# A change to a kernel

A Trainium2 kernel in raw Bass. Each change is traced through the code before it is run; then its result is given, and at the end why.

## The inputs

From the reference program:

~~~python
D_MODEL = 1024
BATCH = 1
SEQ = 512
DEPTH = 1
HEAD_DIM = 64
DIFF_HEADS = 4
DIFF_VDIM = 2 * HEAD_DIM
DIFF_WIDTH = DIFF_HEADS * DIFF_VDIM
DIL_HEADS = 4
DIL_WIDTH = DIL_HEADS * HEAD_DIM
DIL_WINDOWS = (128, 512, 2048)
DIL_DILATIONS = (1, 4, 16)
DIL_NKEYS = DIL_WINDOWS[0] // DIL_DILATIONS[0] + 1
MEM_HEADS = 4
MEM_WIDTH = MEM_HEADS * HEAD_DIM
N_MEM = 256
D_MIX = DIFF_WIDTH + DIL_WIDTH + MEM_WIDTH
C_DIFF_Q = 0
C_DIFF_K = C_DIFF_Q + DIFF_WIDTH
C_DIFF_V = C_DIFF_K + DIFF_WIDTH
C_DIL_Q = C_DIFF_V + DIFF_WIDTH
C_DIL_K = C_DIL_Q + DIL_WIDTH
C_DIL_V = C_DIL_K + DIL_WIDTH
C_MEM_Q = C_DIL_V + DIL_WIDTH
D_IN = C_MEM_Q + MEM_WIDTH
Q_BLOCK = 128
DIL_Q_BLOCK = 64
N_EXPERTS = 32
TOP_K = 4
D_FF = D_MODEL
SWIGLU_ALPHA = 1.702
SWIGLU_LIMIT = 7.0
MOE_BLOCK = 256
NORM_EPS = 1e-5
kernel_name = "hymba_diff_dilated_mem_moe_block"
_drawn_inputs = setup_inputs
def setup_inputs(seed: int = 0) -> dict:
    key = jax.random.key(seed)
    ks = jax.random.split(key, 18)
    f32 = jnp.float32
    def nrm(k, shape, scale):
        return jax.random.normal(k, shape, f32) * scale
    return {
        "x": nrm(ks[0], (BATCH, SEQ, D_MODEL), 1.0),
        "mem": nrm(ks[1], (BATCH, N_MEM, D_MODEL), 1.0),
        "attn_norm_g": 1.0 + nrm(ks[2], (DEPTH, D_MODEL), 0.02),
        "mem_norm_g": 1.0 + nrm(ks[3], (DEPTH, D_MODEL), 0.02),
        "w_in": nrm(ks[4], (DEPTH, D_MODEL, D_IN), D_MODEL ** -0.5),
        "diff_lambda_qk": nrm(ks[5], (DEPTH, 4, HEAD_DIM), 0.1),
        "diff_subln_g": 1.0 + nrm(ks[6], (DEPTH, DIFF_VDIM), 0.02),
        "w_mem_kv": nrm(ks[7], (DEPTH, D_MODEL, 2 * MEM_WIDTH), D_MODEL ** -0.5),
        "w_out": nrm(ks[8], (DEPTH, D_MIX, D_MODEL), D_MIX ** -0.5),
        "ffn_norm_g": 1.0 + nrm(ks[9], (DEPTH, D_MODEL), 0.02),
        "w_router": nrm(ks[10], (DEPTH, D_MODEL, N_EXPERTS), D_MODEL ** -0.5),
        "b_router": nrm(ks[11], (DEPTH, N_EXPERTS), 0.01),
        "w_gate_up": nrm(ks[12], (DEPTH, N_EXPERTS, D_MODEL, 2 * D_FF), D_MODEL ** -0.5),
        "b_gate_up": nrm(ks[13], (DEPTH, N_EXPERTS, 2 * D_FF), 0.01),
        "w_down": nrm(ks[14], (DEPTH, N_EXPERTS, D_FF, D_MODEL), D_FF ** -0.5),
        "b_down": nrm(ks[15], (DEPTH, N_EXPERTS, D_MODEL), 0.01),
        "final_norm_g": 1.0 + nrm(ks[16], (D_MODEL,), 0.02),
    }
def setup_inputs(seed=0):
    import zlib
    import numpy as np
    out = dict(_drawn_inputs(seed))
    spreads = {}
    factors = {'mem_norm_g': 6.366,
     'b_gate_up': 23.871,
     'b_down': 27.567,
     'final_norm_g': 8.171,
     'diff_lambda_qk': 3.029,
     'diff_subln_g': 6.07,
     'ffn_norm_g': 3.053,
     'b_router': 4.22}
    for name, (base, spread) in spreads.items():
        noise = np.random.default_rng([zlib.crc32(name.encode()), seed]).standard_normal(out[name].shape)
        drawn = base * np.exp(spread * noise) if base else spread * noise
        out[name] = __import__('jax').numpy.asarray(drawn.astype(out[name].dtype))
    for name, factor in factors.items():
        out[name] = (out[name] * factor).astype(out[name].dtype)
    return out
~~~

## The kernel

This version passes the check below. Parts that the changes do not touch are left out, as marked.

~~~python
import math
from contextlib import ExitStack
import numpy as np
import concourse.bass as bass
from concourse import mybir
F32 = mybir.dt.float32
F32R = mybir.dt.float32r
I32 = mybir.dt.int32
U32 = mybir.dt.uint32
ALU = mybir.AluOpType
ACT = mybir.ActivationFunctionType
AX_X = mybir.AxisListType.X
P = 128
D = 1024
KT = D // P
# ... lines 16 to 18 left out
DH = 64
HEADS = 4
DIL = ((128, 1), (512, 4), (2048, 16))
E = 32
TOPK = 4
# ... lines 24 to 29 stand in the diff
NEG = -1e30
UC = 512
HALF = KT // 2 * UC
PHASE_A_UNITS = 8
MAX_BLOCKS = 48
MAX_LOOPS = 46
# ... lines 36 to 75 left out
def hymba_layer(nc, x, mem, attn_norm_g, mem_norm_g, w_in, diff_lambda_qk, diff_subln_g, w_mem_kv,
# ... lines 77 to 87 left out
    gu_dram = w_gate_up[0].rearrange("e (k p) n -> e p k n", p=P)
    dn_dram = w_down[0].rearrange("e (k p) n -> e p k n", p=P)
    with ExitStack() as ctx:
        def sb(name, shape, dt):
            return ctx.enter_context(nc.sbuf_tensor(name, shape, dt))
        def sem(name):
            return ctx.enter_context(nc.semaphore(name))
        raw = sb("raw", [P, 6, HALF], F32)
        w_hi = sb("w_hi", [P, 4, HALF], F32R)
        w_lo = sb("w_lo", [P, 4, HALF], F32R)
        R = sb("turned", [P, 2 * KT * S], F32R)
        F = sb("arena", [P, 15360], F32)
        cst = sb("cst", [P, N_CONST], F32)
        gains = sb("gains", [P, 3 * KT + 1], F32)
# ... lines 102 to 108 stand in the diff
        iota = cst[:, C_IOTA:C_IOTA + P]
        g_attn, g_mem, g_ffn = (gains[:, i * KT:(i + 1) * KT] for i in range(3))
# ... lines 111 to 113 left out
        xr = F[:, 0:4096].rearrange("p (t d) -> p t d", t=NT)
# ... lines 115 to 121 left out
        mem_k = F[:, 8704:9216].rearrange("p (t n) -> p t n", t=2)
        pos = F[:, 9216:13312].rearrange("p (h u) -> p h u", h=8)
        probs = F[:, 13312:15360].rearrange("p (i j s) -> p i j s", i=2, j=2)
        diff_v = raw[:, 4, :].rearrange("p (t n) -> p t n", t=NT)
        pt = raw[:, 5, 0:1024].rearrange("p (i s) -> p i s", i=2)
# ... lines 127 to 132 stand in the diff
            at[0] += n
            assert at[0] <= 12288
            return F[:, at[0] - n:at[0]]
# ... lines 136 to 163 left out
        exp_i = tabs[:, 6, :].bitcast(I32)
        loops_i = tabs[:, 7, 0:1].bitcast(I32)
        idx_gather = F[:, 15000:15001].bitcast(I32)
        idx_scatter = F[:, 15001:15002].bitcast(I32)
        bias_in = F[0:2 * E, 0:3 * FF]
# ... lines 169 to 176 stand in the diff
        bias = R[:, 4 * D:7 * D]
        pick = R[:, 7 * D:7 * D + P]
        pick_y = R[:, 7 * D + P:7 * D + 2 * P]
        gains_turned, gains_ready = sem("gains_turned"), sem("gains_ready")
        const_in, gains_in, mem_in, x_in, pos_in, lam_in_s = (
            sem(n) for n in ("const_in", "gains_in", "mem_in", "x_in", "pos_in", "lam_in_s"))
        raw_in = [sem(f"raw_in{i}") for i in range(6)]
        hi_ready, lo_ready, half_used = sem("hi_ready"), sem("lo_ready"), sem("half_used")
        dve_seq = sem("dve_seq")
        squares = sem("squares")
        normed = sem("normed")
        turn_in, turn_hi, turn_lo = sem("turn_in"), sem("turn_hi"), sem("turn_lo")
        proj_in, proj_out = sem("proj_in"), sem("proj_out")
        lam_dots, lam_exp, lam_ready = sem("lam_dots"), sem("lam_exp"), sem("lam_ready")
        sc_ready, max_done, exp_done, prob_ready = (
            sem(n) for n in ("sc_ready", "max_done", "exp_done", "prob_ready"))
        pt_in, pt_out, mix_lo, pv_done, out_done = (
# ... lines 194 to 200 stand in the diff
        chosen_ready, rank_in, hot_ready, tab_in, tab_ready = (
            sem(n) for n in ("chosen_ready", "rank_in", "hot_ready", "tab_in", "tab_ready"))
        bias_in_s, bias_ready = sem("bias_in_s"), sem("bias_ready")
        idx_ready, h_in, y_sent, x1_sent = (sem(n) for n in ("idx_ready", "h_in", "y_sent", "x1_sent"))
# ... lines 205 to 212 stand in the diff
        tasks = attention_tasks()
        real = {t: i for i, t in enumerate(t for t in tasks if t and t[0] != "mix")}
# ... lines 215 to 229 left out
        TILES = [(0, MEM, True, 0, 0), (0, MEM, True, P, 0), (0, MEM, False, MEM, 0), (0, MEM, False, MEM, P)]
# ... lines 231 to 236 left out
        TILES = [t + (all(other[0] != t[0] for other in TILES[n + 1:]),) for n, t in enumerate(TILES)]
# ... lines 238 to 249 left out
        def wait_tile(eng, n):
            if TILES[n][5]:
# ... lines 252 to 261 stand in the diff
            sp.dma_start(mr, mem_rows).then_inc(mem_in, 16)
            sp.dma_start(cst[:, :], const).then_inc(const_in, 16)
            for i, g in enumerate((attn_norm_g, mem_norm_g, ffn_norm_g)):
                sp.dma_start(gain_rows[i * KT:(i + 1) * KT, :], g.rearrange("o (k p) -> (o k) p", p=P)).then_inc(gains_in, 16)
            sp.dma_start(gain_rows[3 * KT:, :], diff_subln_g).then_inc(gains_in, 16)
            def first_phase(half):
                u, k0 = half // 2, half % 2 * (KT // 2)
                sp.dma_start(raw[:, half % 4, :].rearrange("p (k n) -> p k n", k=KT // 2),
                             phase_a[u][:, k0:k0 + KT // 2, :]).then_inc(raw_in[half % 4], 16)
            first_phase(0)
            first_phase(1)
            sp.dma_start(xr, x_rows).then_inc(x_in, 16)
            for half in range(2, 2 * PHASE_A_UNITS):
                if half >= 4:
                    sp.wait_ge(lo_ready, half - 3)
                first_phase(half)
                if half == 3:
# ... lines 279 to 332 stand in the diff
            for t in range(NT):
                sp.wait_ge(fin_out, t + 1)
                sp.dma_start(out_rows[:, t, :], xr[:, t, :]).then_inc(out_sent, 16)
            sp.wait_ge(rows_out, 16 * NT)
            sp.wait_ge(out_sent, 16 * NT)
        @block.gpsimd
        def _(pool):
            pool.dma_start(lam_in, diff_lambda_qk.to_broadcast([P, 4, DH])).then_inc(lam_in_s, 16)
# ... lines 341 to 346 stand in the diff
            for i in range(2):
                pool.dma_start(F[i * E:(i + 1) * E, 0:2 * FF], b_gate_up[0]).then_inc(bias_in_s, 16)
                pool.dma_start(F[i * E:(i + 1) * E, 2 * FF:3 * FF], b_down[0]).then_inc(bias_in_s, 16)
            pool.wait_ge(tab_ready, 1)
            pool.wait_ge(rows_out, 16 * NT)
            pool.dma_start(g_final, final_norm_g.unsqueeze(0).to_broadcast([P, D])).then_inc(gf_in, 16)
            loops = pool.value_load(loops_i[0:1, :], min_val=E - 1, max_val=MAX_LOOPS)
            def gather(column, n):
                n = n if isinstance(n, int) else pool.snap(n)
                pool.tensor_copy(idx_gather, tok_i[:, column]).then_inc(idx_ready, 1)
                pool.wait_ge(idx_ready, n)
                pool.sem_inc(gather_go, 1)
# ... lines 359 to 367 stand in the diff
                pool.tensor_copy(idx_scatter, sum_row_i[:, bass.ds(b, 1)]).then_inc(idx_ready, 1)
                pool.wait_ge(idx_ready, copied)
                pool.wait_ge(y_free, rows)
                pool.sem_inc(scatter_go, 1)
# ... lines 372 to 381 stand in the diff
        @block.scalar
        def _(a):
            def hi(half, slot, raw_ap, raw_sem, value):
                a.wait_ge(raw_sem, value)
                if not isinstance(half, int) or half >= 4:
                    a.wait_ge(half_used, half - 3)
# ... lines 388 to 398 stand in the diff
            a.wait_ge(mem_in, 16)
            for t in range(2):
# ... lines 401 to 406 left out
            for k in range(KT):
                a.wait_ge(turn_in, k + 1)
                a.activation(act_hi[:, k, 0:MEM], psum[k][:, 0:MEM], ACT.Copy,
                             scale=g_mem[:, k:k + 1]).then_inc(turn_hi, 1)
# ... lines 411 to 439 left out
            for i in range(STEPS):
# ... lines 441 to 460 left out
                if is_real(t):
# ... lines 462 to 465 left out
                    if t[0] == "mem":
                        if r >= 2:
                            a.wait_ge(pt_in, turned_index(r - 2) + 1)
                        a.activation(probs[:, r % 2, 0, 0:n], psum[2 * (r % 2)][:, 0:n], ACT.Exp,
                                     bias=st[:, 2:3], scale=SCALE, accum_out=st[:, 4:5]).then_inc(exp_done, 1)
                    else:
                        branches = 2 if t[0] == "diff" else 1
                        for j in range(branches):
                            ins = a.activation(probs[:, r % 2, j, 0:n], probs[:, r % 2, j, 0:n], ACT.Exp,
                                               bias=st[:, 2 + j:3 + j], accum_out=st[:, 4 + j:5 + j])
# ... lines 476 to 480 left out
            for t in range(NT):
                for q in range(2):
                    i = 2 * t + q
                    a.wait_ge(ht_in, i + 1)
                    if t >= 2:
# ... lines 486 to 510 stand in the diff
                a.wait_ge(y_sent, sent)
                for c in range(2):
                    ins = a.activation(y_row[:, c * 512:(c + 1) * 512], psum[4 + c][:, :], ACT.Copy,
                                       scale=gate_t[:, column])
                ins.then_inc(y_free, 1)
            a.wait_ge(tab_ready, 1)
            a.sem_inc(y_free, 1)
# ... lines 518 to 586 stand in the diff
                mean_square(xr[:, t, :], t)
        @block.vector
        def _(v):
            seq = [0]
            def link(ins):
                seq[0] += 1
                ins.then_inc(dve_seq, 1)
                v.wait_ge(dve_seq, seq[0])
            def rsqrt(n):
# ... lines 596 to 599 left out
                for _ in range(3):
                    link(v.scalar_tensor_tensor(out=t1, in0=y, scalar=-0.5, in1=y, op0=ALU.mult, op1=ALU.mult))
                    link(v.tensor_tensor(t2, t1, ms, ALU.mult))
                    link(v.scalar_tensor_tensor(out=y, in0=t2, scalar=1.5, in1=y, op0=ALU.add, op1=ALU.mult))
            def lo(half, slot, raw_ap):
                v.wait_ge(hi_ready, half + 1)
                v.tensor_tensor(w_lo[:, slot, :], raw_ap, w_hi[:, slot, :].bitcast(F32),
# ... lines 607 to 615 stand in the diff
            v.wait_ge(gains_ready, 1)
            v.wait_ge(squares, 2)
            rsqrt(2)
            for t in range(2):
                v.tensor_scalar(mr[:, t, :], mr[:, t, :], nrm[:, 1, t:t + 1], None, ALU.mult).then_inc(normed, 1)
# ... lines 621 to 724 left out
            for i in range(ALL_STEPS):
# ... lines 726 to 731 left out
                if task(i - LAG_V) is not None:
                    finish(task(i - LAG_V))
# ... lines 734 to 751 stand in the diff
                                 top_f[:, :, 0:TOPK].unsqueeze(3).to_broadcast([P, NT, TOPK, E]), ALU.is_equal))
            link(v.tensor_tensor(chosen, picked[:, :, 0, :], picked[:, :, 1, :], ALU.add))
# ... lines 754 to 760 stand in the diff
            for j in (2, 3):
                link(v.scalar_tensor_tensor(out=n_blk, in0=count, scalar=float(P * j), in1=n_blk,
                                            op0=ALU.is_gt, op1=ALU.add))
# ... lines 764 to 795 left out
            pairs = NT * TOPK
# ... lines 797 to 805 left out
            for i in range(4):
                v.tensor_tensor(lane_hot[:, 4 * i:4 * i + 4, :], iota.unsqueeze(1).to_broadcast([P, 4, P]),
                                loc_f[:, 4 * i:4 * i + 4].unsqueeze(2).to_broadcast([P, 4, P]),
                                ALU.is_equal).then_inc(hot_ready, 1)
# ... lines 810 to 815 stand in the diff
            v.wait_ge(tab_in, 1)
            link(v.tensor_copy(tok_f, psum[1][:, 0:MAX_BLOCKS]))
            link(v.tensor_copy(gate_t, psum[1][:, MAX_BLOCKS:2 * MAX_BLOCKS]))
            link(v.tensor_scalar(idle_f, tok_f, 0.0, cst[:, C_IDLE:C_IDLE + 1], ALU.is_equal, ALU.mult))
            link(v.scalar_tensor_tensor(out=tok_f, in0=tok_f, scalar=-1.0, in1=idle_f, op0=ALU.add, op1=ALU.add))
            link(v.tensor_copy(sum_row_i, tok_f))
            link(v.tensor_scalar(tok_f, tok_f, float(S - 1), None, ALU.min))
            v.tensor_copy(tok_i, tok_f).then_inc(tab_ready, 1)
# ... lines 824 to 835 stand in the diff
                                ha[:, 4 * q:4 * q + 4, :].bitcast(F32), ALU.subtract).then_inc(alo_ready, 1)
# ... lines 837 to 938 stand in the diff
            for t in range(NT):
                v.scalar_tensor_tensor(out=xr[:, t, :], in0=xr[:, t, :], scalar=nrm[:, 1, t:t + 1], in1=g_final,
                                       op0=ALU.mult, op1=ALU.mult).then_inc(fin_out, 1)
        @block.tensor
        def _(pe):
            def three(bank, a, b, first=False, last=False):
                pe.matmul(bank, a[0], b[0], start=first, stop=False)
                pe.matmul(bank, a[0], b[1], start=False, stop=False)
                return pe.matmul(bank, a[1], b[0], start=False, stop=last)
            def w_part(slot, c0, c1):
                return w_hi[:, slot, c0:c1], w_lo[:, slot, c0:c1]
            def project(n, part=None):
                u, width, turned_out, c0, s0, is_last = TILES[n]
                bank = psum[proj_bank(n)][:, 0:width]
                for k in range(KT) if part is None else range(part * (KT // 2), (part + 1) * (KT // 2)):
                    half = 2 * u + k // 4
                    at0 = k % 4 * UC + c0
# ... lines 956 to 1065 left out
                                        start=kb == 0, stop=kb == nb - 1)
                    ins.then_inc(pv_done, 1)
# ... lines 1068 to 1074 stand in the diff
                    i = 2 * t + q
                    if i >= 4:
# ... lines 1077 to 1086 left out
            for t in range(NT):
                bank = psum[0][:, t * E:(t + 1) * E]
# ... lines 1089 to 1094 left out
            for i in range(NT * TOPK):
                if i % 4 == 0:
                    pe.wait_ge(hot_ready, i // 4 + 1)
                ins = pe.matmul(psum[1][:, 0:2 * MAX_BLOCKS], lane_hot[:, i, :],
# ... lines 1099 to 1136 stand in the diff
                pe.wait_ge(pick_y_ready, b + 1)
                for c in range(2):
# ... lines 1139 to 1188 stand in the diff
    import concourse.bacc as bacc
    from concourse.bass_utils import run_bass_kernel_spmd
# ... lines 1191 to 1202 left out
~~~

## The check

Each version is built for the chip and then run in the instruction-level simulator with its race detector on. The run must end, and the outputs must be finite and agree with the reference within bounds. A version can fail by a data race, a semaphore race, a deadlock, NaN or inf, wrong values, a read of memory that it has not written, or a refusal by the build. The simulator fills memory that was never written with NaN and refuses most reads of bytes that still belong to an earlier tile.

## Change 1, to the kernel above

~~~diff
--- before.py
+++ after.py
@@ -24,6 +24,7 @@
 FF = 1024
 LIMIT = 7.0
 ALPHA = 1.702
+SIG_LIMIT = 1.0 / (1.0 + math.exp(-ALPHA * LIMIT))
 EPS = 1e-5
 LAM_INIT = 0.8 - 0.6 * math.exp(-0.3 * 0)
 SCALE = DH ** -0.5
@@ -102,7 +103,9 @@
         stat = sb("stat", [P, 8, 8], F32)
         nrm = sb("nrm", [P, 4, 16], F32)
         lamw = sb("lamw", [P, 8], F32)
-        psum = [ctx.enter_context(nc.psum_tensor(f"bank{i}", [P, 512], F32)) for i in range(8)]
+        gu_psum = ctx.enter_context(nc.psum_tensor("gu_bank", [P, 4 * 512], F32))
+        psum = [gu_psum[:, i * 512:(i + 1) * 512] for i in range(4)]
+        psum += [ctx.enter_context(nc.psum_tensor(f"bank{i}", [P, 512], F32))[:, :] for i in range(4, 8)]
         ident = cst[:, C_IDENT:C_IDENT + P]
         tri = cst[:, C_TRI:C_TRI + P]
         ones = cst[:, C_ONES:C_ONES + P]
@@ -127,6 +130,7 @@
         mix = raw[:, 5, 1024:2048].rearrange("p (i n) -> p i n", i=2)
         xn = F[:, 4096:8192].rearrange("p (t d) -> p t d", t=NT)
         hT = F[:, 8192:10240].rearrange("p (i k s) -> p i k s", i=2, k=KT)
+        g_row = F[:, 12288:13312]
         w_rt = F[:, 10240:10496].rearrange("p (k e) -> p k e", k=KT)
         at = [10496]
         def small(n):
@@ -169,8 +173,7 @@
         h_row = F[:, 4096:5120]
         act = F[:, 5120:6144]
         y_row = F[:, 6144:7168]
-        gate_c, up_c, prod_c, sig_c = (F[:, 7168 + 512 * i:7680 + 512 * i].rearrange("p (i n) -> p i n", i=2)
-                                       for i in range(4))
+        up_t, sig_t = F[:, 7168:8192], F[:, 8192:9216]
         g_final = F[:, 9728:10752]
         hx, lx = (R[:, i * D:(i + 1) * D].rearrange("p (k s) -> p k s", k=KT) for i in (0, 1))
         ha, la = (R[:, i * D:(i + 1) * D].rearrange("p (k s) -> p k s", k=KT) for i in (2, 3))
@@ -194,7 +197,7 @@
             sem(n) for n in ("pt_in", "pt_out", "mix_lo", "pv_done", "out_done"))
         x_again, wo_done, x1_ready = sem("x_again"), sem("wo_done"), sem("x1_ready")
         rows_out = sem("rows_out")
-        router_in, router_g = sem("router_in"), sem("router_g")
+        router_in, g_row_in = sem("router_in"), sem("g_row_in")
         ht_in, ht_out, lg_in, lg_out = sem("ht_in"), sem("ht_out"), sem("lg_in"), sem("lg_out")
         top_ready, gates_e = sem("top_ready"), sem("gates_e")
         gather_go, scatter_go = sem("gather_go"), sem("scatter_go")
@@ -205,8 +208,8 @@
         xtp_done, xhi_ready, xlo_ready = sem("xtp_done"), sem("xhi_ready"), sem("xlo_ready")
         atp_done, ahi_ready, alo_ready = sem("atp_done"), sem("ahi_ready"), sem("alo_ready")
         pick_ready, pick_y_ready, ybias_done = sem("pick_ready"), sem("pick_y_ready"), sem("ybias_done")
-        gu_done, gu_free, gate_ready, sig_ready, prod_ready, act_ready = (
-            sem(n) for n in ("gu_done", "gu_free", "gate_ready", "sig_ready", "prod_ready", "act_ready"))
+        gu_done, up_ready, prod_ready, sig_ready, act_ready = (
+            sem(n) for n in ("gu_done", "up_ready", "prod_ready", "sig_ready", "act_ready"))
         y_free = sem("y_free")
         gf_in, fin_in, fin_out = sem("gf_in"), [sem(f"fin_in{t}") for t in range(NT)], sem("fin_out")
         out_sent = sem("out_sent")
@@ -252,10 +255,9 @@
                 eng.wait_ge(half_used, 2 * TILES[n][0] + 2)
             else:
                 eng.wait_ge(proj_in, sum(not t[5] for t in TILES[:n + 1]))
-        def raw_slot(m, h):
-            return (2 * m + h) % 6
-        def raw_value(m, h):
-            return 16 * ((4 if raw_slot(m, h) < 4 else 0) + (2 * m + h) // 6 + 1)
+        GU, DN = KT, KT // 2
+        def raw_value(i):
+            return 16 * ((4 if i % 6 < 4 else 0) + i // 6 + 1)
         block = ctx.enter_context(nc.Block())
         @block.sync
         def _(sp):
@@ -279,54 +281,42 @@
                     sp.dma_start(pos, postab.rearrange("h p u -> p h u")).then_inc(pos_in, 16)
             sp.wait_ge(pt_in, turned[("mix", 0, NT - 1)] + 1)
             sp.dma_start(xr, x_rows).then_inc(x_again, 16)
-            def gate_up(e, c, m, b=None):
-                for h in range(2):
-                    if b is not None or 2 * m + h >= 6:
-                        sp.wait_ge(lo_ready, 11 + 2 * m + h if b is None else b * 12 + (11 + 2 * m + h))
-                    sp.dma_start(raw[:, raw_slot(m, h), :].rearrange("p (k n) -> p k n", k=KT // 2),
-                                 gu_dram[bass.ds(e, 1), :, h * (KT // 2):(h + 1) * (KT // 2), c * UC:(c + 1) * UC]
-                                 .rearrange("e p k n -> p (e k) n")).then_inc(raw_in[raw_slot(m, h)], 16)
-            def down(e, c, m, b=None):
-                for h in range(2):
-                    sp.wait_ge(lo_ready, 11 + 2 * m + h if b is None else b * 12 + (11 + 2 * m + h))
-                    k0 = c * (KT // 2) + h * (KT // 4)
-                    sp.dma_start(raw[:, raw_slot(m, h), :].rearrange("p (k n) -> p k n", k=KT // 4),
-                                 dn_dram[bass.ds(e, 1), :, k0:k0 + KT // 4, :]
-                                 .rearrange("e p k n -> p (e k) n")).then_inc(raw_in[raw_slot(m, h)], 16)
-            sp.wait_ge(lo_ready, 14)
-            gate_up(0, 0, 0)
-            sp.wait_ge(lo_ready, 16)
-            gate_up(0, 1, 1)
+            def gate_up(e, k, i, free=None):
+                if free is not None:
+                    sp.wait_ge(lo_ready, free)
+                sp.dma_start(raw[:, i % 6, :].rearrange("p (e n) -> p e n", e=1),
+                             gu_dram[bass.ds(e, 1), :, k, :]
+                             .rearrange("e p n -> p e n")).then_inc(raw_in[i % 6], 16)
+            def down(e, j, i, free):
+                sp.wait_ge(lo_ready, free)
+                sp.dma_start(raw[:, i % 6, :].rearrange("p (k n) -> p k n", k=2),
+                             dn_dram[bass.ds(e, 1), :, 2 * j:2 * j + 2, :]
+                             .rearrange("e p k n -> p (e k) n")).then_inc(raw_in[i % 6], 16)
+            for k in range(4):
+                gate_up(0, k, k, 13 + k)
             sp.wait_ge(mix_lo, 2 * NT)
             sp.wait_ge(pv_done, NR)
-            gate_up(0, 2, 2)
+            gate_up(0, 4, 4)
+            gate_up(0, 5, 5)
             sp.wait_ge(wo_done, 2 * NT)
             sp.dma_start(sum_dram[0:S, :].rearrange("(t p) d -> p t d", p=P), xr).then_inc(x1_sent, 16)
             for t in range(NT):
                 sp.wait_ge(normed, 6 + t + 1)
                 sp.dma_start(h_dram[t * P:(t + 1) * P, :], xn[:, t, :]).then_inc(rows_out, 16)
-            gate_up(0, 3, 3)
+            gate_up(0, 6, 6, 17)
+            gate_up(0, 7, 7, 18)
             sp.wait_ge(tab_ready, 1)
             loops = sp.value_load(loops_i[0:1, :], min_val=E - 1, max_val=MAX_LOOPS)
-            gate_up(sp.value_load(exp_i[0:1, 1:2], min_val=0, max_val=E - 1), 0, 4)
-            down(0, 0, 5)
             with sp.Fori(1, loops) as b:
-                before, e, after = (sp.value_load(exp_i[0:1, bass.ds(b + i, 1)], min_val=0, max_val=E - 1)
-                                    for i in (-1, 0, 1))
-                gate_up(e, 1, 0, b)
-                gate_up(e, 2, 1, b)
-                gate_up(e, 3, 2, b)
-                down(before, 1, 3, b)
-                gate_up(after, 0, 4, b)
-                down(e, 0, 5, b)
-            before = sp.value_load(exp_i[0:1, bass.ds(loops - 1, 1)], min_val=0, max_val=E - 1)
+                before, e = (sp.value_load(exp_i[0:1, bass.ds(b + i, 1)], min_val=0, max_val=E - 1)
+                             for i in (-1, 0))
+                for k in range(GU):
+                    gate_up(e, k, GU + k, b * 12 + (7 + k))
+                for j in range(DN):
+                    down(before, j, 2 * GU + j, b * 12 + (7 + GU + j))
             e = sp.value_load(exp_i[0:1, bass.ds(loops, 1)], min_val=0, max_val=E - 1)
-            gate_up(e, 1, 0, loops)
-            gate_up(e, 2, 1, loops)
-            gate_up(e, 3, 2, loops)
-            down(before, 1, 3, loops)
-            down(e, 0, 4, loops)
-            down(e, 1, 5, loops)
+            for j in range(DN):
+                down(e, j, GU + j, loops * 12 + (19 + j))
             sp.wait_ge(y_sent, loops * 16 + 32)
             for t in range(NT):
                 sp.dma_start(xr[:, t, :], sum_dram[t * P:(t + 1) * P, :]).then_inc(fin_in[t], 16)
@@ -341,6 +331,7 @@
             pool.wait_ge(exp_done, NR)
             pool.dma_start(w_rt, w_router[0].rearrange("(k p) e -> p k e", p=P)).then_inc(router_in, 16)
             pool.dma_start(br_row, b_router).then_inc(router_in, 16)
+            pool.dma_start(g_row, ffn_norm_g.to_broadcast([P, D])).then_inc(g_row_in, 16)
             pool.wait_ge(normed, 6 + NT)
             pool.wait_ge(x1_sent, 16)
             pool.dma_start(sum_dram[S:ROWS, :], xn[:, 0, :]).then_inc(y_sent, 16)
@@ -359,9 +350,8 @@
                 pool.indirect_dma_start(h_row, None, h_dram,
                                         bass.IndirectOffsetOnAxis(idx_gather, 0)).then_inc(h_in, 16)
             gather(slice(0, 1), 1)
-            for b in (0, 1):
-                pool.wait_ge(xtp_done, b + 1)
-                gather(slice(b + 1, b + 2), b + 2)
+            pool.wait_ge(xtp_done, 1)
+            gather(slice(1, 2), 2)
             def scatter(b, n_idx):
                 copied, rows, sent = pool.snap(n_idx), pool.snap(b + 2), pool.snap(b * 16 + 16)
                 pool.wait_ge(y_sent, sent)
@@ -372,10 +362,9 @@
                 pool.indirect_dma_start(sum_dram, bass.IndirectOffsetOnAxis(idx_scatter, 0),
                                         y_row, None, compute_op=ALU.add).then_inc(y_sent, 16)
             with pool.Fori(1, loops) as b:
-                pool.wait_ge(xtp_done, b + 2)
-                gather(bass.ds(b + 2, 1), b * 2 + 2)
-                scatter(b - 1, b * 2 + 3)
-            scatter(loops - 1, loops * 2 + 2)
+                pool.wait_ge(xtp_done, b + 1)
+                gather(bass.ds(b + 1, 1), b * 2 + 1)
+                scatter(b - 1, b * 2 + 2)
             scatter(loops, loops * 2 + 3)
             pool.wait_ge(y_sent, loops * 16 + 32)
             pool.wait_ge(h_in, loops * 16 + 32)
@@ -388,11 +377,10 @@
                 a.activation(w_hi[:, slot, :], raw_ap, ACT.Copy).then_inc(hi_ready, 1)
             def hi_a(half):
                 hi(half, half % 4, raw[:, half % 4, :], raw_in[half % 4], 16 * (half // 4 + 1))
-            def hi_m(m, h, b=None):
-                half = 16 + 2 * m + h
-                value = raw_value(m, h)
-                hi(half if b is None else b * 12 + half, half % 4, raw[:, raw_slot(m, h), :],
-                   raw_in[raw_slot(m, h)], value if b is None else b * 32 + value)
+            def hi_m(i, b=None):
+                half, value = 16 + i, raw_value(i)
+                hi(half if b is None else (b - 1) * 12 + half, half % 4, raw[:, i % 6, :],
+                   raw_in[i % 6], value if b is None else (b - 1) * 32 + value)
             def mean_square(src, col):
                 a.activation(junk, src, ACT.Square, scale=1.0 / math.sqrt(D),
                              accum_out=nrm[:, 0, col:col + 1]).then_inc(squares, 1)
@@ -486,25 +474,22 @@
                         a.wait_ge(lg_in, t - 1)
                     a.activation(hT[:, t % 2, 4 * q:4 * q + 4, :],
                                  psum[i % 4][:, :].rearrange("p (k s) -> p k s", k=4), ACT.Copy).then_inc(ht_out, 1)
-                hi_m(t // 2, t % 2)
+                hi_m(t)
             a.wait_ge(top_ready, 1)
             for t in range(NT):
                 a.activation(gate_e[:, t, :], top[:, t, 0:TOPK], ACT.Exp, bias=ntop[:, t:t + 1],
                              accum_out=gate_s[:, t:t + 1]).then_inc(gates_e, 1)
             def turn_x(q, n):
                 a.wait_ge(xtp_done, n)
-                bank = psum[6 + q][:, :].rearrange("p (k s) -> p k s", k=4)
-                for k in range(4):
-                    ins = a.activation(hx[:, 4 * q + k, :], bank[:, k, :], ACT.Copy,
-                                       scale=g_ffn[:, 4 * q + k:4 * q + k + 1])
-                ins.then_inc(xhi_ready, 1)
+                a.activation(hx[:, 4 * q:4 * q + 4, :],
+                             psum[6 + q][:, :].rearrange("p (k s) -> p k s", k=4), ACT.Copy).then_inc(xhi_ready, 1)
             def turn_act(q, n):
                 a.wait_ge(atp_done, n)
                 a.activation(ha[:, 4 * q:4 * q + 4, :],
                              psum[6 + q][:, :].rearrange("p (k s) -> p k s", k=4), ACT.Copy).then_inc(ahi_ready, 1)
-            def sigmoid(c, n):
-                a.wait_ge(gate_ready, n)
-                a.activation(sig_c[:, c % 2, :], gate_c[:, c % 2, :], ACT.Sigmoid,
+            def sigmoid(n):
+                a.wait_ge(prod_ready, n)
+                a.activation(sig_t, gu_psum[:, :].rearrange("p (i two) -> p two i", two=2)[:, 0, :], ACT.Sigmoid,
                              scale=ALPHA).then_inc(sig_ready, 1)
             def y_out(used, column, sent):
                 a.wait_ge(half_used, used)
@@ -518,69 +503,31 @@
             loops = a.value_load(loops_i[0:1, :], min_val=E - 1, max_val=MAX_LOOPS)
             turn_x(0, 1)
             turn_x(1, 1)
-            hi_m(2, 0)
-            hi_m(2, 1)
-            hi_m(3, 0)
-            sigmoid(0, 1)
-            hi_m(3, 1)
-            hi_m(4, 0)
-            sigmoid(1, 2)
-            hi_m(4, 1)
-            sigmoid(2, 3)
-            a.wait_ge(half_used, 16 + 2 * 3 + 1)
+            for i in range(4, GU):
+                hi_m(i)
+            for i in range(GU, GU + 3):
+                hi_m(i)
+            sigmoid(1)
             turn_x(0, 2)
-            a.wait_ge(half_used, 16 + 2 * 3 + 2)
             turn_x(1, 2)
-            sigmoid(3, 4)
-            hi_m(5, 0)
-            turn_act(0, 1)
-            hi_m(5, 1)
+            hi_m(GU + 3)
             with a.Fori(1, loops) as b:
-                hi_m(0, 0, b)
-                turn_act(1, b * 2)
-                sigmoid(0, b * 4 + 1)
-                hi_m(0, 1, b)
-                hi_m(1, 0, b)
-                hi_m(1, 1, b)
-                hi_m(2, 0, b)
-                sigmoid(1, b * 4 + 2)
-                hi_m(2, 1, b)
-                hi_m(3, 0, b)
-                sigmoid(2, b * 4 + 3)
-                a.wait_ge(half_used, b * 12 + (16 + 2 * 2 + 1))
+                for i in range(4, 7):
+                    hi_m(GU + i, b)
+                turn_act(0, b)
+                turn_act(1, b)
+                for i in range(7, 12):
+                    hi_m(GU + i, b)
+                sigmoid(b + 1)
                 turn_x(0, b + 2)
-                hi_m(3, 1, b)
-                a.wait_ge(half_used, b * 12 + (16 + 2 * 2 + 2))
                 turn_x(1, b + 2)
-                hi_m(4, 0, b)
-                hi_m(4, 1, b)
-                sigmoid(3, b * 4 + 4)
-                y_out(b * 12 + (16 + 2 * 3 + 2), bass.ds(b - 1, 1), b * 16)
-                hi_m(5, 0, b)
-                turn_act(0, b * 2 + 1)
-                hi_m(5, 1, b)
+                for i in range(12, 16):
+                    hi_m(GU + i, b)
+                y_out(b * 12 + (16 + GU), bass.ds(b - 1, 1), b * 16)
             b = loops
-            hi_m(0, 0, b)
-            turn_act(1, b * 2)
-            sigmoid(0, b * 4 + 1)
-            hi_m(0, 1, b)
-            hi_m(1, 0, b)
-            hi_m(1, 1, b)
-            hi_m(2, 0, b)
-            sigmoid(1, b * 4 + 2)
-            hi_m(2, 1, b)
-            hi_m(3, 0, b)
-            sigmoid(2, b * 4 + 3)
-            hi_m(3, 1, b)
-            hi_m(4, 0, b)
-            sigmoid(3, b * 4 + 4)
-            y_out(b * 12 + (16 + 2 * 3 + 2), bass.ds(b - 1, 1), b * 16)
-            turn_act(0, b * 2 + 1)
-            hi_m(4, 1, b)
-            hi_m(5, 0, b)
-            turn_act(1, b * 2 + 2)
-            hi_m(5, 1, b)
-            y_out(b * 12 + (16 + 2 * 5 + 2), bass.ds(b, 1), b * 16 + 16)
+            turn_act(0, b + 1)
+            turn_act(1, b + 1)
+            y_out(b * 12 + (16 + GU + DN), bass.ds(b, 1), b * 16 + 16)
             for t in range(NT):
                 a.wait_ge(fin_in[t], 16)
                 a.wait_ge(squares, 10 + t)
@@ -607,9 +554,9 @@
                                 ALU.subtract).then_inc(lo_ready, 1)
             def lo_a(half):
                 lo(half, half % 4, raw[:, half % 4, :])
-            def lo_m(m, h, b=None):
-                half = 16 + 2 * m + h
-                lo(half if b is None else b * 12 + half, half % 4, raw[:, raw_slot(m, h), :])
+            def lo_m(i, b=None):
+                half = 16 + i
+                lo(half if b is None else (b - 1) * 12 + half, half % 4, raw[:, i % 6, :])
             v.wait_ge(gains_turned, 1)
             link(v.tensor_copy(gains[:, :], psum[0][:, 0:3 * KT + 1]))
             v.tensor_scalar(g_mix, g_mix, 1.0 - LAM_INIT, None, ALU.mult).then_inc(gains_ready, 1)
@@ -734,18 +681,19 @@
                 if i in SPLIT:
                     lo_a(SPLIT[i])
             v.wait_ge(router_in, 32)
-            v.tensor_tensor(w_rt, w_rt, g_ffn.unsqueeze(2).to_broadcast([P, KT, E]), ALU.mult).then_inc(router_g, 1)
+            v.wait_ge(g_row_in, 16)
             v.wait_ge(squares, 6 + NT)
             rsqrt(NT)
             for t in range(NT):
-                v.tensor_scalar(xn[:, t, :], xr[:, t, :], nrm[:, 1, t:t + 1], None, ALU.mult).then_inc(normed, 1)
+                v.scalar_tensor_tensor(out=xn[:, t, :], in0=xr[:, t, :], scalar=nrm[:, 1, t:t + 1], in1=g_row,
+                                       op0=ALU.mult, op1=ALU.mult).then_inc(normed, 1)
             for t in range(NT):
                 v.wait_ge(lg_in, t + 1)
                 link(v.tensor_copy(lg[:, t, :], psum[4 + t][:, 0:E]))
                 link(v.max(top[:, t, :], lg[:, t, :]))
                 link(v.max_index(top_i[:, t, :], top[:, t, :], lg[:, t, :]))
                 if t < NT - 1:
-                    lo_m(t // 2, t % 2)
+                    lo_m(t)
             v.tensor_scalar(ntop, top[:, :, 0], -1.0, None, ALU.mult).then_inc(top_ready, 1)
             link(v.tensor_copy(top_f, top_i))
             link(v.tensor_tensor(picked, iota[:, 0:E].unsqueeze(1).unsqueeze(1).to_broadcast([P, NT, TOPK, E]),
@@ -754,7 +702,7 @@
             link(v.tensor_tensor(chosen, chosen, picked[:, :, 2, :], ALU.add))
             v.tensor_tensor(chosen, chosen, picked[:, :, 3, :], ALU.add).then_inc(chosen_ready, 1)
             link(v.memset(cum, 0.0))
-            lo_m(1, 1)
+            lo_m(3)
             v.wait_ge(rank_in, 1)
             count = psum[0][:, NT * E:(NT + 1) * E]
             link(v.tensor_scalar(n_blk, count, float(P), 1.0, ALU.is_gt, ALU.add))
@@ -810,6 +758,8 @@
             v.wait_ge(bias_in_s, 64)
             v.wait_ge(half_used, 16)
             v.memset(R[2 * E:P, 4 * D:7 * D].bitcast(F32), 0.0)
+            up_bias = bias_in[:, 0:2 * FF].rearrange("p (i two) -> p two i", two=2)[:, 1, :]
+            link(v.tensor_scalar(up_bias, up_bias, 1.0, None, ALU.add))
             link(v.tensor_copy(bias[0:2 * E, :], bias_in))
             v.tensor_tensor(bias[E:2 * E, :], bias_in[E:2 * E, :], bias[E:2 * E, :].bitcast(F32),
                             ALU.subtract).then_inc(bias_ready, 1)
@@ -824,12 +774,8 @@
             v.wait_ge(tab_ready, 1)
             def turn_x(q, n):
                 v.wait_ge(xhi_ready, n)
-                bank = psum[6 + q][:, :].rearrange("p (k s) -> p k s", k=4)
-                for k in range(4):
-                    kk = 4 * q + k
-                    ins = v.scalar_tensor_tensor(out=lx[:, kk, :], in0=bank[:, k, :], scalar=g_ffn[:, kk:kk + 1],
-                                                 in1=hx[:, kk, :].bitcast(F32), op0=ALU.mult, op1=ALU.subtract)
-                ins.then_inc(xlo_ready, 1)
+                v.tensor_tensor(lx[:, 4 * q:4 * q + 4, :], psum[6 + q][:, :].rearrange("p (k s) -> p k s", k=4),
+                                hx[:, 4 * q:4 * q + 4, :].bitcast(F32), ALU.subtract).then_inc(xlo_ready, 1)
             def turn_act(q, n):
                 v.wait_ge(ahi_ready, n)
                 v.tensor_tensor(la[:, 4 * q:4 * q + 4, :], psum[6 + q][:, :].rearrange("p (k s) -> p k s", k=4),
@@ -837,102 +783,55 @@
             def choose(into, ready, column):
                 v.tensor_scalar(into, cst[:, C_ROWMOD:C_ROWMOD + 1].to_broadcast([P, P]), exp_f[:, column], None,
                                 ALU.is_equal).then_inc(ready, 1)
-            def clamp(c, n):
+            def clamp(n):
                 v.wait_ge(gu_done, n)
-                pairs = psum[c][:, :].rearrange("p (i two) -> p two i", two=2)
-                v.tensor_scalar(gate_c[:, c % 2, :], pairs[:, 0, :], LIMIT, None, ALU.min).then_inc(gate_ready, 1)
-                v.tensor_scalar(up_c[:, c % 2, :], pairs[:, 1, :], LIMIT, -LIMIT, ALU.min,
-                                ALU.max).then_inc(gu_free, 1)
-                v.wait_ge(gu_free, n + 4)
-                v.scalar_tensor_tensor(out=prod_c[:, c % 2, :], in0=up_c[:, c % 2, :], scalar=1.0,
-                                       in1=gate_c[:, c % 2, :], op0=ALU.add, op1=ALU.mult).then_inc(prod_ready, 1)
-            def activate(c, n):
+                pairs = gu_psum[:, :].rearrange("p (i two) -> p two i", two=2)
+                v.tensor_scalar(up_t, pairs[:, 1, :], 1.0 + LIMIT, 1.0 - LIMIT, ALU.min, ALU.max).then_inc(up_ready, 1)
+                v.wait_ge(up_ready, n)
+                v.scalar_tensor_tensor(out=up_t, in0=pairs[:, 0, :], scalar=LIMIT, in1=up_t, op0=ALU.min,
+                                       op1=ALU.mult).then_inc(prod_ready, 1)
+            def activate(n, turns):
                 v.wait_ge(sig_ready, n)
-                v.wait_ge(prod_ready, n)
-                v.tensor_tensor(act[:, c * 256:(c + 1) * 256], prod_c[:, c % 2, :], sig_c[:, c % 2, :],
-                                ALU.mult).then_inc(act_ready, 1)
-            v.sem_inc(gu_free, 4)
+                if turns is not None:
+                    v.wait_ge(atp_done, turns)
+                v.scalar_tensor_tensor(out=act, in0=sig_t, scalar=SIG_LIMIT, in1=up_t, op0=ALU.min,
+                                       op1=ALU.mult).then_inc(act_ready, 1)
             loops = v.value_load(loops_i[0:1, :], min_val=E - 1, max_val=MAX_LOOPS)
             choose(pick, pick_ready, slice(0, 1))
             turn_x(0, 1)
             turn_x(1, 2)
-            lo_m(2, 0)
-            lo_m(2, 1)
-            clamp(0, 1)
-            lo_m(3, 0)
-            activate(0, 1)
-            lo_m(3, 1)
-            clamp(1, 2)
-            lo_m(4, 0)
-            activate(1, 2)
-            lo_m(4, 1)
-            clamp(2, 3)
-            activate(2, 3)
+            for i in range(4, GU):
+                lo_m(i)
+            for i in range(GU, GU + 2):
+                lo_m(i)
+            clamp(1)
+            choose(pick, pick_ready, slice(1, 2))
+            choose(pick_y, pick_y_ready, slice(0, 1))
+            lo_m(GU + 2)
             turn_x(0, 3)
             turn_x(1, 4)
-            v.wait_ge(gu_done, 4)
-            choose(pick, pick_ready, slice(1, 2))
-            clamp(3, 4)
-            activate(3, 4)
-            choose(pick_y, pick_y_ready, slice(0, 1))
-            lo_m(5, 0)
-            turn_act(0, 1)
-            lo_m(5, 1)
-            clamp(0, 5)
+            activate(1, None)
+            lo_m(GU + 3)
             with v.Fori(1, loops) as b:
-                lo_m(0, 0, b)
+                for i in range(4, 7):
+                    lo_m(GU + i, b)
+                turn_act(0, b * 2 - 1)
                 turn_act(1, b * 2)
-                lo_m(0, 1, b)
-                lo_m(1, 0, b)
-                activate(0, b * 4 + 1)
-                lo_m(1, 1, b)
-                clamp(1, b * 4 + 2)
-                lo_m(2, 0, b)
-                activate(1, b * 4 + 2)
-                lo_m(2, 1, b)
-                clamp(2, b * 4 + 3)
-                lo_m(3, 0, b)
-                activate(2, b * 4 + 3)
+                for i in range(7, 11):
+                    lo_m(GU + i, b)
+                clamp(b + 1)
+                choose(pick, pick_ready, bass.ds(b + 1, 1))
+                lo_m(GU + 11, b)
                 turn_x(0, b * 2 + 3)
-                lo_m(3, 1, b)
                 turn_x(1, b * 2 + 4)
-                v.wait_ge(gu_done, b * 4 + 4)
-                choose(pick, pick_ready, bass.ds(b + 1, 1))
-                lo_m(4, 0, b)
-                clamp(3, b * 4 + 4)
-                lo_m(4, 1, b)
-                activate(3, b * 4 + 4)
+                activate(b + 1, b)
                 v.wait_ge(ybias_done, b)
                 choose(pick_y, pick_y_ready, bass.ds(b, 1))
-                lo_m(5, 0, b)
-                turn_act(0, b * 2 + 1)
-                lo_m(5, 1, b)
-                clamp(0, b * 4 + 5)
+                for i in range(12, 16):
+                    lo_m(GU + i, b)
             b = loops
-            lo_m(0, 0, b)
-            turn_act(1, b * 2)
-            lo_m(0, 1, b)
-            lo_m(1, 0, b)
-            activate(0, b * 4 + 1)
-            lo_m(1, 1, b)
-            clamp(1, b * 4 + 2)
-            lo_m(2, 0, b)
-            activate(1, b * 4 + 2)
-            lo_m(2, 1, b)
-            clamp(2, b * 4 + 3)
-            lo_m(3, 0, b)
-            activate(2, b * 4 + 3)
-            lo_m(3, 1, b)
-            clamp(3, b * 4 + 4)
-            v.wait_ge(ybias_done, b)
-            choose(pick_y, pick_y_ready, bass.ds(b, 1))
-            lo_m(4, 0, b)
-            activate(3, b * 4 + 4)
             turn_act(0, b * 2 + 1)
-            lo_m(4, 1, b)
-            lo_m(5, 0, b)
             turn_act(1, b * 2 + 2)
-            lo_m(5, 1, b)
             v.wait_ge(gf_in, 16)
             v.wait_ge(squares, 10 + NT)
             rsqrt(NT)
@@ -1068,7 +967,6 @@
             pe.wait_ge(exp_done, NR)
             pe.wait_ge(out_done, NR)
             pe.wait_ge(router_in, 32)
-            pe.wait_ge(router_g, 1)
             for t in range(NT):
                 pe.wait_ge(normed, 6 + t + 1)
                 for q in range(2):
@@ -1099,38 +997,32 @@
                                 blk_hot[:, i, 0:2, :].rearrange("p j b -> p (j b)"),
                                 start=i == 0, stop=i == NT * TOPK - 1)
             ins.then_inc(tab_in, 1)
-            def half_in(m, h, b):
-                half = 16 + 2 * m + h
-                pe.wait_ge(lo_ready, half + 1 if b is None else b * 12 + (half + 1))
+            def half_in(i, b):
+                half = 16 + i
+                pe.wait_ge(lo_ready, half + 1 if b is None else (b - 1) * 12 + (half + 1))
                 return half % 4
-            def gate_up(m, c, b, n_free, rows=None, n_pick=None, turns=None):
-                pe.wait_ge(gu_free, n_free)
-                for h in range(2):
-                    slot = half_in(m, h, b)
-                    if rows is not None:
-                        pe.wait_ge(xlo_ready, rows[h])
-                    for kk in range(4):
-                        k = 4 * h + kk
-                        ins = three(psum[c][:, :], (hx[:, k, :], lx[:, k, :]), w_part(slot, kk * UC, (kk + 1) * UC),
-                                    first=k == 0)
-                    ins.then_inc(half_used, 1)
-                    if turns is not None:
-                        turn_acts(h, turns[h])
-                if n_pick is not None:
-                    pe.wait_ge(pick_ready, n_pick)
-                pe.matmul(psum[c][:, :], pick, bias[:, c * 512:(c + 1) * 512], start=False,
-                          stop=True).then_inc(gu_done, 1)
+            def gate_up(k, i, b):
+                slot = half_in(i, b)
+                for c in range(4):
+                    ins = three(psum[c], (hx[:, k, :], lx[:, k, :]), w_part(slot, c * 512, (c + 1) * 512),
+                                first=k == 0)
+                ins.then_inc(half_used, 1)
+            def gu_bias(n_pick):
+                pe.wait_ge(pick_ready, n_pick)
+                for c in range(4):
+                    ins = pe.matmul(psum[c], pick, bias[:, c * 512:(c + 1) * 512], start=False, stop=True)
+                ins.then_inc(gu_done, 1)
             def turn_rows(n_h):
                 pe.wait_ge(h_in, n_h)
                 for k in range(KT):
                     ins = pe.transpose(psum[6 + k // 4][:, k % 4 * P:(k % 4 + 1) * P],
                                        h_row[:, k * P:(k + 1) * P], ident)
                 ins.then_inc(xtp_done, 1)
-            def turn_acts(q, n):
+            def turn_acts(n):
                 pe.wait_ge(act_ready, n)
-                for k in range(4):
-                    c0 = (4 * q + k) * P
-                    ins = pe.transpose(psum[6 + q][:, k * P:(k + 1) * P], act[:, c0:c0 + P], ident)
+                for k in range(KT):
+                    ins = pe.transpose(psum[6 + k // 4][:, k % 4 * P:(k % 4 + 1) * P],
+                                       act[:, k * P:(k + 1) * P], ident)
                 ins.then_inc(atp_done, 1)
             def y_bias(b):
                 pe.wait_ge(y_free, b + 1)
@@ -1139,50 +1031,46 @@
                     ins = pe.matmul(psum[4 + c][:, :], pick_y, bias[:, 2 * FF + c * 512:2 * FF + (c + 1) * 512],
                                     start=True, stop=False)
                 ins.then_inc(ybias_done, 1)
-            def down(m, u, b, n_act, turn=None):
-                pe.wait_ge(alo_ready, n_act)
-                for h in range(2):
-                    slot = half_in(m, h, b)
-                    for kk in range(2):
-                        k = 4 * u + 2 * h + kk
-                        for c in range(2):
-                            at0 = kk * D + c * 512
-                            ins = three(psum[4 + c][:, :], (ha[:, k, :], la[:, k, :]),
-                                        w_part(slot, at0, at0 + 512), last=k == KT - 1)
-                    ins.then_inc(half_used, 1)
-                    if turn is not None and h == 0:
-                        turn_acts(1, turn)
+            def down(j, i, b):
+                slot = half_in(i, b)
+                for kk in range(2):
+                    k = 2 * j + kk
+                    for c in range(2):
+                        at0 = kk * D + c * 512
+                        ins = three(psum[4 + c], (ha[:, k, :], la[:, k, :]),
+                                    w_part(slot, at0, at0 + 512), last=k == KT - 1)
+                ins.then_inc(half_used, 1)
             turn_rows(16)
+            pe.wait_ge(xlo_ready, 1)
+            for k in range(GU):
+                if k == 4:
+                    pe.wait_ge(xlo_ready, 2)
+                gate_up(k, k, None)
             pe.wait_ge(bias_ready, 1)
-            gate_up(0, 0, None, 1, rows=(1, 2), n_pick=1)
-            gate_up(1, 1, None, 2)
+            gu_bias(1)
             turn_rows(32)
-            gate_up(2, 2, None, 3)
-            gate_up(3, 3, None, 4)
-            gate_up(4, 0, None, 5, rows=(3, 4), n_pick=2, turns=(2, 4))
-            y_bias(0)
-            down(5, 0, None, 1)
             pe.wait_ge(tab_ready, 1)
             loops = pe.value_load(loops_i[0:1, :], min_val=E - 1, max_val=MAX_LOOPS)
             with pe.Fori(1, loops) as b:
-                gate_up(0, 1, b, b * 4 + 2)
+                pe.wait_ge(sig_ready, b)
+                pe.wait_ge(xlo_ready, b * 2 + 2)
+                for k in range(GU):
+                    gate_up(k, GU + k, b)
+                    if k == 2:
+                        turn_acts(b)
+                gu_bias(b + 1)
                 pe.wait_ge(alo_ready, b * 2)
                 turn_rows(b * 16 + 32)
-                gate_up(1, 2, b, b * 4 + 3)
-                gate_up(2, 3, b, b * 4 + 4)
-                down(3, 1, b, b * 2)
-                gate_up(4, 0, b, b * 4 + 5, rows=(b * 2 + 3, b * 2 + 4), n_pick=b + 2, turns=(b * 4 + 2, b * 4 + 4))
-                y_bias(b)
-                down(5, 0, b, b * 2 + 1)
+                y_bias(b - 1)
+                for j in range(DN):
+                    down(j, 2 * GU + j, b)
             b = loops
-            gate_up(0, 1, b, b * 4 + 2)
-            gate_up(1, 2, b, b * 4 + 3)
-            gate_up(2, 3, b, b * 4 + 4)
-            down(3, 1, b, b * 2)
-            turn_acts(0, b * 4 + 2)
+            pe.wait_ge(xlo_ready, b * 2 + 4)
+            turn_acts(b + 1)
             y_bias(b)
-            down(4, 0, b, b * 2 + 1, turn=b * 4 + 4)
-            down(5, 1, b, b * 2 + 2)
+            pe.wait_ge(alo_ready, b * 2 + 2)
+            for j in range(DN):
+                down(j, GU + j, b + 1)
 _INS = ["x", "mem", "attn_norm_g", "mem_norm_g", "w_in", "diff_lambda_qk", "diff_subln_g", "w_mem_kv", "w_out",
         "ffn_norm_g", "w_router", "b_router", "w_gate_up", "b_gate_up", "w_down", "b_down", "final_norm_g"]
 def kernel(**inputs):
~~~

### Trace

1. Hunks in order.
- Constant `SIG_LIMIT` is added.
- PSUM: `gu_psum` [P, 2048] replaces the first four bank tensors; `psum[0..3]` are its slices.
- `g_row` = F[12288:13312].
- `up_t` and `sig_t` replace four chunk buffers in F[7168:9216].
- Semaphores: `g_row_in`, `up_ready` in; `router_g`, `gu_free`, `gate_ready` out.
- SP: weights stream by k row, raw slot `i % 6`, eight gate/up and four down loads a block.
- Pool: `g_row` load; one gather less ahead.
- ACT: plain `turn_x`, one sigmoid per block from PSUM, new loop order.
- DVE: gain into `xn`, `w_rt` unscaled, 1 added to the up bias, whole-block `clamp`/`activate`.
- PE: k-outer `gate_up` over four banks, `gu_bias`, `turn_acts` whole, downs of the previous block inside the loop.

2. Half numbering. The prologue uses i = 0..7 (halves 16..23). Loop b uses i = 8..19 plus 12(b-1). The end uses `down(j, GU + j, b + 1)`, halves 24+j+12·loops. ACT in loop b covers i = 12..23, and DVE the same. At b=1 it reaches i=23, which is the next trip's i=11. On the last trip i=20..23 are the four final downs. Nothing is skipped or doubled. Since 12 divides by 4 and 6, the static slots hold.

3. Raw counts. Slots 0..3 took four loads each in phase A, so `raw_value(0)` = 80, and `raw_value(4)` = 16. `raw_value(8)` = 96 and `raw_value(20)` = 128 = 96+32. Two loads per slot per trip give 32. These agree.

4. Does SP overwrite raw too early? `gate_up(0, k, k, 13 + k)` replaces half 12+k, freed at lo count 13+k. i=6 waits 17, the count after i=0. In the loop i=8+k at b=1 waits 19+k, and i-6 = 2+k is half 18+k, count 19+k. i=16 waits 27, count of i=10 (half 26). The last downs wait loops·12+19+j, the same formula one trip on. Slots 4 and 5 (`diff_v`, `pt`, mix) still follow `mix_lo` and `pv_done`.

5. Can the w slots deadlock? ACT waits `half_used` half-3. Prologue: i=10 (half 26) needs 23, reached after PE's k=6. i=11 needs 24, after k=7. Loop b=1: i=12..14 need 25..27, from PE k=0..2, which need lo of i=8..10; DVE does 8 and 9 before `clamp(1)`, 10 after. PE then reaches `turn_acts(1)`, needing `activate(1, None)`, needing `sigmoid(1)`, all before the loops. i=15 needs 28, k=3 on i=11, split before the loop. i=19 needs 32, k=7. i=20..23 need 33..36, the downs. ACT runs ahead of no missing product.

6. DVE middle trip: lo 12..14, `turn_act`, lo 15..18, `clamp(b+1)`. PE's `gu_done` b+1 needs lo up to 15 and `pick_ready` b+1; the prologue makes 2 and each trip adds one after its clamp, giving b+1 before trip b. Then `turn_x` counts 2b+3 and 2b+4 need `xtp_done` b+2, from `turn_rows` after `gu_bias`, which needs `alo_ready` 2b, already given by this trip's `turn_act`. `ybias_done` b comes from `y_bias(b - 1)`, needing `y_free` b (one initial, one per earlier trip) and `pick_y_ready` b. No cycle appears.

7. Gather and scatter. idx counts: 1, 2, then 2b+1 and 2b+2, last 2·loops+3. Trip b gathers column b+1 after `xtp_done` b+1, so `h_row` and the former index read are finished; PE trip b waits `h_in` 16b+32, which is b+2 gathers. The total loops+2 matches the final wait. Scatter b-1 waits `y_free` b+1 and `y_sent` 16b. `y_out` in trip b waits `half_used` 12b+24, the count after that trip's downs, and `y_sent` 16b. The column limit is 47, within 48.

8. Do banks 0..3 collide? Clamp's two DVE reads finish before `prod_ready`; `sigmoid` waits that; PE's next group waits `sig_ready` b. So PE write, DVE read, ACT read are strictly serial. At the start, `xlo_ready` 1 follows DVE's table reads of `psum[1]`. Each bank gets start only at k=0 on its first product, and the groups sit in separate 2 KiB banks, so no `has_written` clearing crosses. The Trainium skill's advanced page allows one instruction to read several PSUM banks; each instruction has one PSUM tensor input. Each matmul output is 512 fp32.

9. Banks 6 and 7. `turn_rows(32)` follows `xlo_ready` 2 (waited at k=4). `turn_acts(b)` follows `xlo_ready` 2b+2. `turn_rows` in the loop follows `alo_ready` 2b. The tail waits `xlo_ready` 2·loops+4. Every reader is drained by a semaphore.

10. hx/lx reuse: ACT rewrites after `xtp_done` of a transpose behind all gate/up matmuls; the TensorE page states that matmuls complete in program order. `gu_bias` is also ahead. ha/la: `atp_done` b lies behind the earlier downs.

11. `up_t`, `sig_t`, `act`. `clamp` waits `up_ready` before reading `up_t` back. `activate(b + 1, b)` waits `atp_done` b before rewriting `act`. `sigmoid(b+1)` waits `prod_ready` b+1, and ACT has already passed `atp_done` b, which follows `activate(b)`; `sig_t` is free. In-place `up_t` is element aligned.

12. Arithmetic. (up+1) clamped to [-6, 8] equals clamp(up, ±7)+1. Sigmoid is increasing, so min(sig, `SIG_LIMIT`) equals sigmoid of the clipped gate. Odd bias columns get +1 in both row groups before the hi/lo split, under `link`. Gain in `xn` reaches both router and experts once; w_rt and `turn_x` lost theirs. Block experts: gate/up `exp[b]`, downs `exp[b-1]`, tail `exp[loops]`; gate column b-1 in `y_out`. Values agree.

13. DMA shapes: [P, 1, 2048] on both sides for gate/up, [P, 2, 1024] for down; HALF is 2048.

14. `g_row` bytes overlap `pos`. Pool loads after `exp_done` NR, when scores using `pos` are past; `small` stops at 12288 and `probs` starts at 13312. DVE waits `g_row_in` 16. Could `junk` or another left-out view lie there while ACT squares x1? Those lines are left out, so no fault can be rested on them.

15. Removed waits: `router_g` guarded a multiply that is gone; `gu_free` is replaced by `sig_ready`; `bias_ready` still precedes the first bias matmul.

16. Weighing: no count, order or value fails. The riskiest new access is ACT reading all four gate/up banks, closed by `pe.wait_ge(sig_ready, b)`; the hidden layout around `g_row` is the residue. The forecast is that it passes.

Verdict before the run: it passes the check (chance of passing: 84 in 100).

### Result

The version deadlocked.

~~~text
DeadlockException: Deadlock detected!
simulate(): machine quiescent with 6 timeline(s) still parked — deadlock:
  Core 0: ACT waits for SP, SP waits for DVE, DVE waits for ACT.
  The program has branches, so an instruction said to be still to come may never run.
  Core 0: ACT is stuck at I-1044 (RegisterAlu, just before kernel.py:377): raw_in2 (Sem110) is 1072 and must be >= 1088. SP I-285 (DMACopy, kernel.py:292) would add 16, but comes 1 instruction after I-4412, where SP is stuck.
  Core 0: SP is stuck at I-4412 (FusedRegOps, just before kernel.py:292): lo_ready (Sem115) is 396 and must be >= 403. DVE I-2124 (TensorTensor, kernel.py:553) adds 1 on each pass of its loop, and DVE is stuck in that loop at I-2196; 11 more instructions would add to it.
  Core 0: DVE is stuck at I-2196 (TensorTensor, kernel.py:553): hi_ready (Sem114) is 396 and must be >= 397. ACT I-988 (Activation, kernel.py:377) adds 1 on each pass of its loop, and ACT is stuck in that loop at I-1044; 11 more instructions would add to it.
  Core 0: PE is stuck at I-4296 (RegisterAlu, just before kernel.py:1024): xlo_ready (Sem164) is 66 and must be >= 68. DVE I-2177 (TensorTensor, kernel.py:777) adds 1 on each pass of its loop, and DVE is stuck in that loop at I-2196; 1 more instruction would add to it.
  Core 0: PL is stuck at I-410 (EventSemaphore, just before kernel.py:362): y_free (Sem176) is 31 and must be >= 32. ACT I-1079 (Activation, kernel.py:498) adds 1 on each pass of its loop, and ACT is stuck in that loop at I-1044; 1 more instruction would add to it.
~~~

## Trying a fix

SP is parked in `down`: 403 is `loops * 12 + 19`, so `loops` is 32 and SP has left its loop. `raw_in2` is 1072 = 80 + 31·32: `Fori(1, loops)` ran trips 1 to 31 only. ACT, in trip 31 at i=20, wants 16·8 + 30·32 = 1088, the load of i=8 in trip 32. DVE therefore stops at `lo_ready` 396, and SP waits in a circle. PE's 68 is the tail's `2 * 32 + 4`; 31 trips give 66. The old tail ran gate/up chunks 1 to 3 of block `loops` itself; change 1 removed those loads, products and `scatter(loops - 1)`, but kept the exclusive bound. Lowering SP's 403 would feed wrong weights and leave blocks undone. All five engines need trip `loops`, which every new tail count presumes, so each bound needs one more.

~~~diff
--- before.py
+++ after.py
@@ -308,5 +308,5 @@
             sp.wait_ge(tab_ready, 1)
             loops = sp.value_load(loops_i[0:1, :], min_val=E - 1, max_val=MAX_LOOPS)
-            with sp.Fori(1, loops) as b:
+            with sp.Fori(1, loops + 1) as b:
                 before, e = (sp.value_load(exp_i[0:1, bass.ds(b + i, 1)], min_val=0, max_val=E - 1)
                              for i in (-1, 0))
@@ -362,5 +362,5 @@
                 pool.indirect_dma_start(sum_dram, bass.IndirectOffsetOnAxis(idx_scatter, 0),
                                         y_row, None, compute_op=ALU.add).then_inc(y_sent, 16)
-            with pool.Fori(1, loops) as b:
+            with pool.Fori(1, loops + 1) as b:
                 pool.wait_ge(xtp_done, b + 1)
                 gather(bass.ds(b + 1, 1), b * 2 + 1)
@@ -512,5 +512,5 @@
             turn_x(1, 2)
             hi_m(GU + 3)
-            with a.Fori(1, loops) as b:
+            with a.Fori(1, loops + 1) as b:
                 for i in range(4, 7):
                     hi_m(GU + i, b)
@@ -813,5 +813,5 @@
             activate(1, None)
             lo_m(GU + 3)
-            with v.Fori(1, loops) as b:
+            with v.Fori(1, loops + 1) as b:
                 for i in range(4, 7):
                     lo_m(GU + i, b)
@@ -1052,5 +1052,5 @@
             pe.wait_ge(tab_ready, 1)
             loops = pe.value_load(loops_i[0:1, :], min_val=E - 1, max_val=MAX_LOOPS)
-            with pe.Fori(1, loops) as b:
+            with pe.Fori(1, loops + 1) as b:
                 pe.wait_ge(sig_ready, b)
                 pe.wait_ge(xlo_ready, b * 2 + 2)
~~~

With trip 32, `raw_in2` reaches 1104, SP's 403 and PE's 68 are met, Pool makes `loops + 2` gathers and `loops + 1` scatters, and the half count ends at `12 * loops + 28`. Column `b + 1` reaches at most 47 of 48. The risks are that the loop bound refuses an expression, that a left-out table is narrower than 48, or that the tail, never reached before, hides a race. A pass is likely. Chance of passing: 83 in 100.

The patched version passed the check.

The run confirms that `loops + 1` is accepted as a bound and that all five engines finish with the tail counts met; the patched version was not run on a chip. It cures the fault, adds no wait and gives up no part of the change. No single bound was tested alone. Two corrections: "the tail, never reached before" is false for SP and PE, which were already parked in their tails. Lowering SP's 403 alone would bring no wrong weights into a product either: PE would still be parked before its last products, because its `xlo_ready` wait needs 68 and 31 trips give 66.

## Why change 1 failed

A loop with an exclusive end leaves its last index to the code behind it, as the printed old tails show. They ran that index themselves; once its work is taken out of the tails, the loops of all five engines have to run it. A chip would be harmed too (not run there): these are the kernel's own semaphore waits, and the Trainium skill's page on debugging hangs lists an unsatisfiable set of waits as a cause.

The trace in hindsight. Step 2 went wrong: "Nothing is skipped or doubled." It took "the last trip" to be `loops` without checking the upper bound of `Fori(1, loops)`. Step 4's "the same formula one trip on" and step 7's "The total loops+2 matches the final wait" rest on the same assumption.

The old Pool lines show the bound. They ran `scatter(b - 1, ...)` in the loop and then `scatter(loops - 1, ...)` and `scatter(loops, ...)`. An inclusive loop would have scattered `loops - 1` twice. The old gathers, 3 + (`loops` - 1), equal the `loops` + 2 of the final `h_in` wait only with an exclusive bound.

In the failing version there are 2 + (`loops` - 1) gathers, one short of `pool.wait_ge(h_in, loops * 16 + 32)`. Index copies reach 2·`loops` in the loop, so `scatter(loops, loops * 2 + 3)` could get only 2·`loops` + 1.

Steps 6 and 12 hold for the trips before the last, but not for the hand-over to the tails, where step 6's "No cycle appears" fails. Step 9 names the tail's `xlo_ready` wait of 2·`loops` + 4 without counting to it; only 2·`loops` + 2 arrive. Step 16's "no count, order or value fails" is therefore false.

To carry over. When work moves between a pipelined loop and its tail, establish whether the loop's end is exclusive (an old tail can show it). Then count the increments through the last trip that runs against the tail's waits, and check that every block is still done once.
